# A change to a kernel

A Trainium2 kernel in Tile. Each change is traced through the code before it is run; then its result is given, and at the end why.

## The inputs

From the reference program:

~~~python
D_MODEL = 1024
BATCH = 1
SEQ = 2048
DEPTH = 1
DEC_BATCH = 8
DEC_SEQ = 4
PAST_LEN = 2048
PAGE_SIZE = 128
MIX_W = D_MODEL
M_WIDTH = MIX_W // 2
M_HEADS = 4
M_DV = M_WIDTH // M_HEADS
M_DK = M_DV // 2
QK_W = 2 * M_HEADS * M_DK
CONV_W = 4
CHUNK = 128
A_WIDTH = MIX_W - M_WIDTH
A_HEADS = 8
A_HD = A_WIDTH // A_HEADS
A_KV = 2
A_GROUP = A_HEADS // A_KV
KV_W = A_KV * A_HD
WINDOW = 128
D_FF = 4 * D_MODEL
P_DIM = 256
PROJ_W = QK_W + 2 * M_WIDTH + 2 * M_HEADS + A_WIDTH + 2 * KV_W
EPS = 1e-6
kernel_name = "hymba_mlstm_swa_sink_decode_step"
F32 = jnp.float32
_drawn_inputs = setup_inputs
def setup_inputs(seed: int = 0) -> dict:
    key = jax.random.key(seed)
    ks = jax.random.split(key, 26)
    def nrm(k, shape, s):
        return jax.random.normal(k, shape, F32) * s
    def gain(k, width):
        return 1.0 + 0.1 * jax.random.normal(k, (DEPTH, width), F32)
    b_i = nrm(ks[0], (DEPTH, M_HEADS), 0.1)
    b_f = 3.0 + nrm(ks[1], (DEPTH, M_HEADS), 0.5)
    return {
        'x_prompt': nrm(ks[2], (BATCH, SEQ, D_MODEL), 1.0),
        'x_sample': nrm(ks[3], (DEC_BATCH, DEC_SEQ, D_MODEL), 1.0),
        'p_prompt': nrm(ks[4], (DEPTH, BATCH, SEQ, P_DIM), 1.0),
        'p_sample': nrm(ks[5], (DEPTH, DEC_BATCH, DEC_SEQ, P_DIM), 1.0),
        'state_mlstm_c': nrm(ks[6], (DEPTH, DEC_BATCH, M_HEADS, M_DK, M_DV), 0.5),
        'state_mlstm_n': nrm(ks[7], (DEPTH, DEC_BATCH, M_HEADS, M_DK), 1.0),
        'state_mlstm_m': nrm(ks[8], (DEPTH, DEC_BATCH, M_HEADS), 1.0),
        'state_mlstm_conv': nrm(ks[9], (DEPTH, DEC_BATCH, CONV_W - 1, QK_W), 1.0),
        'cache_swa_k': nrm(ks[10], (DEPTH, DEC_BATCH, WINDOW, A_KV, A_HD), 1.0),
        'cache_swa_v': nrm(ks[11], (DEPTH, DEC_BATCH, WINDOW, A_KV, A_HD), 1.0),
        'norm_mix_pre': gain(ks[12], D_MODEL),
        'w_in': nrm(ks[13], (DEPTH, D_MODEL, PROJ_W), D_MODEL ** -0.5),
        'b_gates': jnp.concatenate([b_i, b_f], axis=-1),
        'conv_w': nrm(ks[14], (DEPTH, CONV_W, QK_W), CONV_W ** -0.5),
        'mlstm_norm': gain(ks[15], M_WIDTH),
        'attn_sinks': nrm(ks[16], (DEPTH, A_HEADS), 1.0),
        'attn_norm': gain(ks[17], A_WIDTH),
        'w_out': nrm(ks[18], (DEPTH, MIX_W, D_MODEL), MIX_W ** -0.5),
        'norm_mix_post': gain(ks[19], D_MODEL),
        'norm_ffn_pre': gain(ks[20], D_MODEL),
        'w_up': nrm(ks[21], (DEPTH, D_MODEL, D_FF), D_MODEL ** -0.5),
        'w_down': nrm(ks[22], (DEPTH, D_FF, D_MODEL), D_FF ** -0.5),
        'norm_ffn_post': gain(ks[23], D_MODEL),
        'w_pgate': nrm(ks[24], (DEPTH, D_MODEL, D_MODEL), D_MODEL ** -0.5),
        'w_pproj': nrm(ks[25], (DEPTH, P_DIM, D_MODEL), P_DIM ** -0.5),
    }
def setup_inputs(seed=0):
    import zlib
    import numpy as np
    out = dict(_drawn_inputs(seed))
    spreads = {}
    factors = {}
    for name, (base, spread) in spreads.items():
        noise = np.random.default_rng([zlib.crc32(name.encode()), seed]).standard_normal(out[name].shape)
        drawn = base * np.exp(spread * noise) if base else spread * noise
        out[name] = __import__('jax').numpy.asarray(drawn.astype(out[name].dtype))
    for name, factor in factors.items():
        out[name] = (out[name] * factor).astype(out[name].dtype)
    return out
~~~

## The kernel

This version passes the check below. Parts that the changes do not touch are left out, as marked.

~~~python
from contextlib import ExitStack
import numpy as np
import concourse.bass as bass
import concourse.tile as tile
from concourse import mybir
from concourse._compat import with_exitstack
F32 = mybir.dt.float32
F32R = mybir.dt.float32r
BF16 = mybir.dt.bfloat16
AF = mybir.ActivationFunctionType
ALU = mybir.AluOpType
PSUM = bass.MemoryType.PSUM
DRAM = bass.MemoryType.DRAM
P = 128
D = 1024
SEQ = 2048
NB = SEQ // P
KT = D // P
DB = 8
DT = 4
NS = DB * DT
MH = 4
MK = 64
MV = 128
AH = 8
AD = 64
WIN = 128
FF = 4096
PD = 256
EPS = 1e-6
BIG = 1e30
O_QK, O_V, O_O, O_G, O_QA, O_KA, O_VA = 0, 512, 1024, 1536, 1544, 2056, 2184
CHUNKS = ((0, 1, 2), (3, 4, 5), (6, 7, 8), (9, 10, 11), (12, 13), (14, 15))
GROUPS = (
    ((0, 1, 2), (3, 4, 5)),
    ((6, 7, 8), (9, 10, 11)),
    ((12, 13), (14, 15)),
)
CMAX = 3
HS = NS // 2
UW = CMAX * P
WT = 528
FS = 2
QB = 5
SPACE = 6.0
MPACE = 3.0
GBUF = 2
UENG = "d", "d", "ppp", "ppp", "", "p", "pp"
FAST = 4, 2, 2
TSP = 1.4
WBUF = 5
WIDE = 4
DECW = 20.0
DECF = 1.0
UPW = 7.0, 7.0
UPS = 2.8, 3.5
XTW = 2.5, 2.5
XTS = 2.8, 2.8
LBUF = 3
MIXW = 6.0
LODVE = 2
# ... lines 62 to 67 stand in the diff
    t = np.arange(P)[None, :]
    mask = np.where(s <= t, 0.0, BIG).astype(np.float32)
    bt = np.arange(NS)
    ok = (bt[:, None] // DT == bt[None, :] // DT) & (bt[:, None] <= bt[None, :])
    masks = np.zeros((P, NS), np.float32)
    masks[:NS] = np.where(ok, 0.0, BIG)
    q = np.arange(P)[:, None] + WIN
    k = np.arange(2 * WIN)[None, :]
    d = q - k
    bias = np.zeros((P, 4, 2 * WIN), np.float32)
    for j in range(4):
        bias[:, j] = np.where((d >= 0) & (d <= WIN), -(2.0 ** -(j + 1)) * d, -BIG)
    row = np.arange(P)
    rg, rb, rt = row // NS, (row % NS) // DT, row % DT
    kb = np.concatenate([np.repeat(np.arange(DB), WIN), np.repeat(np.arange(DB), DT)])
    kp = np.concatenate([np.tile(np.arange(WIN), DB), WIN + np.tile(np.arange(DT), DB)])
    ds_ = rt[:, None] + WIN - kp[None, :]
    valid = (rb[:, None] == kb[None, :]) & (ds_ >= 0) & (ds_ <= WIN)
    slope = 2.0 ** -(rg + 1.0)
    bias_s = np.where(valid, -slope[:, None] * ds_, -BIG).astype(np.float32)
    sel4 = np.zeros((P, MH, P), np.float32)
    for h in range(MH):
        sel4[h, h, :] = 1.0
    selp = np.zeros((P, 2, P), np.float32)
    for h in range(MH):
        selp[h, h // 2, (h % 2) * MK : (h % 2) * MK + MK] = 1.0
    sels = np.zeros((P, DB // 2, P), np.float32)
    for b in range(DB):
        sels[b, b // 2, (b % 2) * MK : (b % 2) * MK + MK] = 1.0
    bmask = np.zeros((P, DB), np.float32)
    bmask[:NS] = (bt[:, None] // DT == np.arange(DB)[None, :])
    qmask = np.zeros((P, DB // 2, NS), np.float32)
    for kt in range(DB // 2):
        for e in range(2):
            qmask[e * MK : (e + 1) * MK, kt, :] = (bt // DT == 2 * kt + e)[None, :]
    a = np.concatenate([ident, mask, selp.reshape(P, -1), bias.reshape(P, -1)], axis=1)
    b = np.concatenate(
        [masks, sel4[:, :, :NS].reshape(P, -1), sels.reshape(P, -1), bmask, qmask.reshape(P, -1), bias_s], axis=1
    )
    return np.ascontiguousarray(a, np.float32), np.ascontiguousarray(b, np.float32)
def bc(ap, axis, n):
    v = ap.unsqueeze(axis)
    shape = list(v.shape)
    shape[axis] = n
    return v.broadcast_to(tuple(shape))
class Flow:
    def __init__(self, tc):
        self.tc, self.pe, self.t, self.sides = tc, tc.nc.tensor, 0.0, []
    def issue(self, ins, out, x, passes):
        self.tc.keep_in_program_order(ins)
        n = 1
        for d in list(out.shape)[1:]:
            n *= d
        us = max(0.107, passes * n / 2400.0)
        self.t += us / 2 if out.shape[0] == 64 and passes == 4 else us
    def matmul(self, out, lhsT, rhs, start, stop):
        ins = self.pe.matmul(out, lhsT, rhs, start=start, stop=stop)
# ... lines 125 to 127 left out
    def side(self):
        s = Side()
        self.sides.append(s)
        return s
    def step(self, s):
        while s.gens:
            try:
                s.ready = self.t + next(s.gens[0])
# ... lines 136 to 138 left out
    def tick(self):
        for s in self.sides:
            if s.gens and s.ready <= self.t:
                self.step(s)
    def wait(self, us):
        end = self.t + us
        while self.t < end:
            r = [s.ready for s in self.sides if s.gens]
# ... lines 147 to 149 left out
                return
            self.t = max(self.t, t)
            self.tick()
    def drain(self, s):
        while s.gens:
            if s.ready > self.t:
                self.wait(s.ready - self.t)
            self.step(s)
class Side:
    def __init__(self):
        self.gens, self.ready = [], 0.0
    def add(self, gen):
        self.gens.append(gen)
@with_exitstack
def hybrid_layer(ctx: ExitStack, tc: tile.TileContext, A, O):
    nc = tc.nc
    act, dve, pool = nc.scalar, nc.vector, nc.gpsimd
    pe = Flow(tc)
    swa, mls, tsp = pe.side(), pe.side(), pe.side()
    dma = nc.sync.dma_start
    xp = A["x_prompt"].rearrange("b t d -> (b t) d")
    xs = A["x_sample"].rearrange("b t d -> (b t) d")
    pp_in = A["p_prompt"].rearrange("l b t d -> (l b t) d")
    ps_in = A["p_sample"].rearrange("l b t d -> (l b t) d")
    w_in = A["w_in"].rearrange("l k n -> (l k) n")
    w_out = A["w_out"].rearrange("l k n -> (l k) n")
    w_up = A["w_up"].rearrange("l k n -> (l k) n")
    w_down = A["w_down"].rearrange("l k n -> (l k) n")
    w_pg = A["w_pgate"].rearrange("l k n -> (l k) n")
    w_pp = A["w_pproj"].rearrange("l k n -> (l k) n")
    y_p = O[0].rearrange("b t d -> (b t) d")
    y_s = O[1].rearrange("b t d -> (b t) d")
    const = ctx.enter_context(tc.tile_pool(name="const", bufs=1))
    dram = ctx.enter_context(tc.tile_pool(name="dram", bufs=1, space=DRAM))
    ps_mm = ctx.enter_context(tc.tile_pool(name="ps_mm", bufs=3, space=PSUM))
    ps_s = ctx.enter_context(tc.tile_pool(name="ps_s", bufs=2, space=PSUM))
    ps_m = ctx.enter_context(tc.tile_pool(name="ps_m", bufs=2, space=PSUM))
    ps_o = ctx.enter_context(tc.tile_pool(name="ps_o", bufs=1, space=PSUM))
    def psum(pool_, nm):
        return pool_.tile([P, 512], F32, tag="ps", name=nm)
    def split(hi, lo, src):
        act.copy(hi, src)
        dve.tensor_tensor(lo, src, hi.bitcast(F32), ALU.subtract)
    def split_gain(hi, lo, src, g):
        n = src.shape[2]
        t = jp.tile([P, 4, P], F32, tag="g", name="g" + tname(), bufs=GBUF)[: src.shape[0], : src.shape[1], :n]
        dve.tensor_tensor(t, src, bc(g, 2, n), ALU.mult)
        act.copy(hi, t)
        dve.tensor_tensor(lo, t, hi.bitcast(F32), ALU.subtract)
    names = iter(range(10**6))
    tname = lambda: str(next(names))
    turns = 0
    def weng():
        nonlocal turns
        turns += 1
        return dve if turns % LODVE == 0 else pool
    def wsplit(hi, lo, src, eng=None):
# ... lines 207 to 340 stand in the diff
    xpool = es_proj.enter_context(tc.tile_pool(name="xpool", bufs=3))
    xq = {}
    def load_x(src, n, nm):
        x = xpool.tile([P, D], F32, tag="x", name=nm)
        dma(x[:n], src)
        return x
    xq[0] = load_x(xp[0:P, :], P, "x0")
    nca = A["const_a"].shape[1]
    ident = const.tile([P, P], F32, name="ident")
    dma(ident, A["const_a"][:, 0:P])
    nhalf = const.tile([P, 1], F32, name="nhalf")
    pool.memset(nhalf, -0.5)
    ones = const.tile([P, 1], F32, name="ones")
    pool.memset(ones, 1.0)
    rsa = const.tile([P, NB], F32, name="rsa")
    rq = const.tile([P, NB + 1, 2], F32, name="rq")
    prow = const.tile([32, P], F32, name="prow")
    pcol = const.tile([P, 32], F32, name="pcol")
    g_ffn = [pcol[:, k : k + 4] for k in (0, 4)]
    g_mix = [pcol[:, k : k + 4] for k in (8, 12)]
    cw = [[pcol[:, 16 + j * 4 + m : 17 + j * 4 + m] for j in range(4)] for m in range(4)]
    bi = const.tile([MH, 2], F32, name="bi")
    sink = const.tile([P, AH], F32, name="sink")
    def parameters():
        dma(prow[0:8], A["norm_ffn_pre"].rearrange("l (k p) -> (l k) p", p=P))
        dma(prow[8:12], A["mlstm_norm"].rearrange("l (k p) -> (l k) p", p=P))
        for s in range(2):
            dma(prow[12:16, s * AD : (s + 1) * AD], A["attn_norm"][:, s * 256 : (s + 1) * 256].rearrange("l (j d) -> (l j) d", d=AD))
        dma(prow[16:32], A["conv_w"].rearrange("l j (k p) -> (l j k) p", p=P))
        dma(bi[:, 0:1], A["b_gates"][:, 0:MH].rearrange("l h -> h l"))
        dma(bi[:, 1:2], A["b_gates"][:, MH : 2 * MH].rearrange("l h -> h l"))
        dma(sink, A["attn_sinks"][0:1, :].broadcast_to((P, AH)))
        yield 5.0
        pcp = psum(ps_m, "pcp")
        pe.transpose(pcp[:, 0:32], prow, ident[:32, :32])
        dve.tensor_copy(pcol[:, 0:16], pcp[:, 0:16])
        dve.tensor_scalar(pcol[:, 16:32], pcp[:, 16:32], 0.5, None, ALU.mult)
    def row_rstd(x, n, dim, tag, nm):
        t = small.tile([P, 3], F32, tag="rs" + tag, name=nm + "t")
        junk = jp.tile([P, D], BF16, tag="j", name=nm + "j", bufs=2)
        act.activation(junk[:n, :dim], x, AF.Square, accum_out=t[:n, 0:1])
        dve.tensor_scalar(t[:n, 1:2], t[:n, 0:1], 1.0 / dim, EPS, ALU.mult, ALU.add)
        pool.tensor_tensor(t[:n, 2:3], t[:n, 1:2], nhalf[:n], ALU.pow)
        return t[:, 2:3]
    class Chunk:
        def __init__(self, pool_, nm):
            self.h, self.l = (
                [pool_.tile([P, KT // 2, UW], F32R, tag=f"{t}{e}", name=f"{nm}{t}{e}") for e in range(2)]
                for t in "hl"
            )
        def at(self, k, c):
            return self.h[k // 4][:, k % 4, c], self.l[k // 4][:, k % 4, c]
        def part(self, e, c):
            return self.h[e][:, :, c], self.l[e][:, :, c]
    def transpose_split(src, hi, lo, pool_, nm, g=None):
        n = src.shape[1] // P
        v = psum(pool_, nm + "t")[:, : n * P].rearrange("p (k t) -> p k t", k=n)
# ... lines 398 to 403 left out
    def transpose_split_s(src, st, nk, pool_, nm, g=None):
# ... lines 405 to 423 left out
    yd = [[dram.tile([P, 512], F32, name=f"yd{b}{e}") for e in range(2)] for b in range(NB)]
    yds = [dram.tile([NS, 512], F32, name=f"yds{e}") for e in range(2)]
    x1d = [dram.tile([P, D], F32, name=f"x1d{b}") for b in range(NB)]
    x1ds = dram.tile([NS, D], F32, name="x1ds")
    es1 = ExitStack()
    keep = es1.enter_context(tc.tile_pool(name="keep", bufs=1, side="right"))
    cst = keep.tile([P, nca - P], F32, name="cst")
# ... lines 431 to 433 left out
    gpre = keep.tile([P, D], F32, name="gpre")
    dma(gpre, A["norm_mix_pre"][0:1, :].broadcast_to((P, D)))
    zsd = dram.tile([NS, 2312], F32, name="zsd")
    Z_V, Z_O, Z_QK, Z_QA, Z_G, Z_KA, Z_VA = 0, 512, 1024, 1536, 2048, 2056, 2184
    hist0 = keep.tile([P, 4, 3], F32, name="hist0")
    pool.memset(hist0, 0.0)
    zero = keep.tile([MH, P], F32, name="zero")
    pool.memset(zero, 0.0)
    pm = es1.enter_context(tc.tile_pool(name="pm", bufs=1, side="right"))
    sm = es1.enter_context(tc.tile_pool(name="sm", bufs=2, side="right"))
    es0 = ExitStack()
    pw = es0.enter_context(tc.tile_pool(name="pw", bufs=1, side="right"))
    sw = es0.enter_context(tc.tile_pool(name="sw", bufs=2, side="right"))
    cv_pool = es_proj.enter_context(tc.tile_pool(name="cv", bufs=2))
# ... lines 448 to 468 left out
    def transpose_x(x, blocks, i, e, pool_):
        hs = slice(e * 512, e * 512 + 512)
        c = slice(i * P, (i + 1) * P)
        transpose_split(xq[blocks[i]][:, hs], *x.part(e, c), pool_, f"x{blocks[i]}{e}")
    def project(ci, blocks):
# ... lines 474 to 479 left out
        cols = lambda i: slice(i * P, (i + 1) * P)
        def samp(w, n, zoff, nm):
            ps = psum(ps_mm, "sp" + nm)
            for k in range(KT):
                mm2s(ps[:, :n], stS[:, k], w(k), k == 0, k == KT - 1)
# ... lines 485 to 490 left out
        wg = by2(ring.take(4))
# ... lines 492 to 499 left out
        def window_keys(i):
            b = blocks[i]
            kd = pw.tile([P, 2, 2, AD], F32, tag="kd", name=f"kd{b}", bufs=2)
# ... lines 503 to 508 left out
        def gates_values(i):
            b = blocks[i]
            ps = psum(ps_mm, f"gv{b}")
            for k in range(KT):
                mm3(ps[:, :264], x.at(k, cols(i)), wg(k), k == 0, k == KT - 1)
# ... lines 514 to 516 left out
            r["gv"].append(gv)
# ... lines 518 to 529 left out
        if sample:
            stS = keep.tile([P, KT, 2 * NS], F32R, name="stS")
            transpose_split_s(xq["s"], stS, KT, ps_mm, "xs")
# ... lines 533 to 540 left out
        for half in range(2):
            wa = by2(ring.take(4))
            for m in (2 * half, 2 * half + 1):
                ps = psum(ps_mm, f"qa{ci}{m}")
                ms = slice((m % 2) * P, (m % 2 + 1) * P)
                for k in range(KT):
                    w = [t[:, ms] for t in wa(k)]
                    mm3(ps[:, :W], w, x.at(k, slice(0, W)), k == 0, k == KT - 1)
# ... lines 549 to 552 left out
                for s in range(2):
                    src = ps[s * AD : (s + 1) * AD, :W]
                    sc = 0.125 if s == 0 else 2.0
                    act.mul(t[:AD, s, :W], src, sc)
                    dve.scalar_tensor_tensor(t[AD:, s, :W], src, sc, t[:AD, s, :W].bitcast(F32), ALU.mult, ALU.subtract)
                r["qa"].append(t)
                if m == 0:
                    gates(ci, blocks, r)
                elif m <= nb:
# ... lines 562 to 571 left out
        for half in range(2):
            wq = by2(ring.take(4))
            for m in (2 * half, 2 * half + 1):
                ps = psum(ps_mm, f"qk{ci}{m}")
                ms = slice((m % 2) * P, (m % 2 + 1) * P)
                for k in range(KT):
                    w = [t[:, ms] for t in wq(k)]
                    mm3(ps[:, :W], w, x.at(k, slice(0, W)), k == 0, k == KT - 1)
# ... lines 580 to 596 left out
                r["qk"].append(t)
# ... lines 598 to 600 left out
        for nm, zoff in (("v", Z_V), ("o", Z_O)):
# ... lines 602 to 605 left out
            for k in range(KT):
                ((h, l),) = ring.take()
                for i in range(nb):
                    mm3(pss[i], x.at(k, cols(i)), (h[:, :512], l[:, :512]), k == 0, k == KT - 1)
                    if k < KT - 1:
                        pe.tick()
                if sample:
                    if k == 0:
                        psS = psum(ps_mm, "sp" + nm)
                    mm2s(psS, stS[:, k], (h[:, :512], l[:, :512]), k == 0, k == KT - 1)
# ... lines 616 to 623 left out
            for i, b in enumerate(blocks):
# ... lines 625 to 634 left out
                r[nm].append(t)
# ... lines 636 to 640 left out
    def gate_logs(fx, t1):
# ... lines 642 to 644 left out
        dve.scalar_tensor_tensor(fx, fx, 0.0, t1, ALU.min, ALU.subtract)
# ... lines 646 to 658 left out
    def gate_scans(ci, blocks, r):
# ... lines 660 to 670 left out
        for i in range(nb):
            c = slice(i * P, (i + 1) * P)
            dve.tensor_tensor_scan(bt[:, c], lf[:, c], zero, 0.0, ALU.add, ALU.add)
        dve.tensor_tensor(R[:, 0, :W], R[:, 0, :W], bt[:, :W], ALU.subtract)
        for i in range(nb):
            c = slice(i * P, (i + 1) * P)
# ... lines 677 to 682 left out
        dve.tensor_tensor(b3(R[:, 1, :W]), bc(mp[:, 0:nb], 2, P), Mv, ALU.subtract)
        dve.scalar_tensor_tensor(R[:, 2, :W], bt[:, :W], -1.0, Mt[:, :W], ALU.mult, ALU.subtract)
        dve.tensor_tensor(b3(R[:, 3, :W]), b3(R[:, 0, :W]), Mv[:, :, P - 1 : P].broadcast_to((MH, nb, P)), ALU.subtract)
        mbd = dram.tile([MH, CMAX * P], F32, tag="mbd", name=f"mbd{ci}", bufs=2)
# ... lines 687 to 713 left out
    def mlstm_finish(num, e_col, sig, y, n, nm):
# ... lines 715 to 725 left out
        for h in range(MH):
            c = slice(h * MV, (h + 1) * MV)
            dve.scalar_tensor_tensor(y[:n, c], num[:n, h, 0:MV], t[:n, 20 + h : 21 + h], sig[:n, c], ALU.mult, ALU.mult)
    def mlstm_chunk(r, blocks):
        nonlocal C
        qk, col = r["qk"], r["col"]
        rows = lambda h: slice((h % 2) * MK, (h % 2) * MK + MK)
# ... lines 733 to 742 left out
        def finish():
            if todo and len(r.get("o", ())) == len(blocks):
# ... lines 745 to 750 left out
        for i, b in enumerate(blocks):
            c = slice(i * P, (i + 1) * P)
# ... lines 753 to 764 left out
            for h in range(MH):
                pe.matmul(pS[h % 2][:, h // 2], qk[2 + h // 2][rows(h), c], qk[h // 2][rows(h), c], start=True, stop=True)
# ... lines 767 to 775 left out
            if C is not None:
                pX = [psum(ps_m, f"mX{b}{p}").rearrange("p (h t) -> p h t", h=2) for p in range(2)]
                for h in range(MH):
                    pe.matmul(pX[h % 2][:, h // 2, :130], qk[h // 2][rows(h), c], C[rows(h), h // 2], start=True, stop=True)
# ... lines 780 to 793 left out
            for h in range(MH):
                pe.matmul(pU[rows(h), h // 2, :130], kw[:, h], v[:, h], start=True, stop=True)
# ... lines 796 to 804 left out
            todo.append((i, num))
# ... lines 806 to 810 left out
    def swa_chunk(r, blocks):
# ... lines 812 to 815 left out
        def scores(i, j):
# ... lines 817 to 821 left out
            ks = slice(i * P + lo, i * P + 2 * P)
# ... lines 823 to 853 left out
        def values(i, j):
# ... lines 855 to 858 left out
            for k in range(k0, 2):
                vw = r["gv"][i] if k else prev["va"]
                for s in range(2):
                    vs = slice(136 + s * AD, 136 + (s + 1) * AD)
                    pe.matmul(pO[s * AD : (s + 1) * AD, j], vw[:, vs], pt[:, s, k], start=k == k0, stop=k == 1)
# ... lines 864 to 873 left out
            sums.append((i, ss))
# ... lines 875 to 892 left out
    def decode_mlstm(sp):
# ... lines 894 to 906 left out
        for out, cache, off in ((12, "cache_swa_k", Z_KA), (13, "cache_swa_v", Z_VA)):
# ... lines 908 to 910 left out
            dma(oc[:, WIN - DT : WIN, :], zsd[:, off : off + 128].rearrange("(b t) c -> b t c", t=DT))
# ... lines 912 to 945 left out
        dve.scalar_tensor_tensor(R[:, 0], pg[:MH, 0:NS], bi[:, 0:1], bt, ALU.add, ALU.subtract)
# ... lines 947 to 952 left out
        dve.tensor_tensor(v3(R[:, 1]), bc(mps, 2, DT), v3(Mt), ALU.subtract)
        dve.scalar_tensor_tensor(R[:, 2], bt, -1.0, Mt, ALU.mult, ALU.subtract)
        dve.tensor_tensor(v3(R[:, 3]), v3(R[:, 0]), v3(Mt)[:, :, DT - 1 : DT].broadcast_to((MH, DB, DT)), ALU.subtract)
# ... lines 956 to 981 left out
        rows = lambda h: slice((h % 2) * MK, (h % 2) * MK + MK)
        pS = [psum(ps_s, f"dpS{e}")[:NS, : 2 * NS].rearrange("p (h t) -> p h t", h=2) for e in range(2)]
        for h in range(MH):
            pe.matmul(pS[h % 2][:, h // 2], qk[rows(h), 2 + h // 2], qk[rows(h), h // 2], start=True, stop=True)
# ... lines 986 to 1021 left out
        for e in range(2):
            er = slice(e * MK, (e + 1) * MK)
# ... lines 1024 to 1062 left out
        for e in range(2):
            er = slice(e * MK, (e + 1) * MK)
# ... lines 1065 to 1067 left out
    def decode_swa(sp):
# ... lines 1069 to 1086 left out
        qv = pq3[:AD, 0:256].rearrange("p (h t) -> p h t", h=AH)
        for h in range(AH):
            o = (h % 4) * 128 + (h // 4) * 64
            pe.transpose(qv[:, h], zqa[:, o : o + AD], ident[:NS, :NS])
        qt = sp.tile([AD, 2, P], F32, name="sqt")
        act.mul(qt[:, 0], pq3[:AD, 0:128], 0.125)
        act.mul(qt[:, 1], pq3[:AD, 128:256], 2.0)
        yield 1.5
        for kv in range(2):
            kts = sp.tile([AD, nk], F32, tag="skts", name=f"skts{kv}", bufs=1)
            for g in range(0, DB, 4):
                pk = psum(ps_s, f"dpk{kv}{g}")
                for b in range(4):
                    pe.transpose(pk[:AD, b * P : (b + 1) * P], kc[:, g + b, kv * AD : (kv + 1) * AD], ident)
                act.copy(kts[:, g * P : (g + 4) * P], pk[:AD, :])
                yield 1.0
            pk = psum(ps_s, f"dpkn{kv}")
            pe.transpose(pk[:AD, 0:NS], zkv[:, kv * AD : (kv + 1) * AD], ident[:NS, :NS])
            act.copy(kts[:, DB * P : nk], pk[:AD, 0:NS])
# ... lines 1106 to 1108 left out
            for q, (a, n) in enumerate(((0, 512), (512, 512), (1024, NS))):
# ... lines 1110 to 1140 left out
            for b in range(DB):
                pe.matmul(pO[:, 0:AD], pts[:, b], vc[:, b, kv * AD : (kv + 1) * AD], start=b == 0, stop=False)
            pe.matmul(pO[:, 0:AD], pts[:NS, 8], zkv[:, 128 + kv * AD : 128 + (kv + 1) * AD], start=False, stop=True)
            for g in range(4):
                rw = slice(g * NS, (g + 1) * NS)
                o = (g * 2 + kv) * AD
                act.activation(y[:, o : o + AD], pO[rw, 0:AD], AF.Copy, scale=t[rw, 7:8])
# ... lines 1148 to 1151 left out
    def decode():
        yield DECW
        for dec in (decode_mlstm, decode_swa):
            with tc.tile_pool(name=dec.__name__, bufs=1, side="right", reuse_waits="tile") as sp:
                for us in dec(sp):
                    yield DECF * us
    for ci, blocks in enumerate(CHUNKS):
# ... lines 1159 to 1165 left out
    tpB = es2.enter_context(tc.tile_pool(name="tpB", bufs=1, reuse_waits="tile"))
    fpA = es2.enter_context(tc.tile_pool(name="fpA", bufs=3, reuse_waits="tile"))
    fpB = es2.enter_context(tc.tile_pool(name="fpB", bufs=3, reuse_waits="tile"))
    gp = es2.enter_context(tc.tile_pool(name="gp", bufs=1, reuse_waits="tile"))
    es_lp = ExitStack()
    lp = es_lp.enter_context(tc.tile_pool(name="lp", bufs=LBUF, reuse_waits="tile"))
    def open_lp():
        nonlocal es_lp, lp
        es_lp = ExitStack()
        lp = es_lp.enter_context(tc.tile_pool(name="lp", bufs=LBUF, side="right", reuse_waits="tile"))
# ... lines 1176 to 1180 left out
    def load(src, n, nm):
        t = lp.tile([P, D], F32, tag="ld", name=nm)
        dma(t[:n], src)
        return t
    ms = {}
    def finished(b, half, g, scale):
        n, nm = tok(b)
# ... lines 1188 to 1192 left out
        eng = (pool, dve)[half]
        eng.tensor_tensor(v, v, g[:n, half * 512 : half * 512 + 512], ALU.mult)
    def residual(b, rs, x):
        n, nm = tok(b)
        for half in range(2):
            hs = slice(half * 512, half * 512 + 512)
            dve.scalar_tensor_tensor(f[b][:n, hs], f[b][:n, hs], rs, x[:n, hs], ALU.mult, ALU.add)
    def rstd(b):
        n, nm = tok(b)
# ... lines 1202 to 1207 left out
    cols = lambda i: slice(i * P, (i + 1) * P)
# ... lines 1209 to 1215 left out
    def post_mix(b, src, x1dst):
        n, nm = tok(b)
        i = NB if b == "s" else b
        x = load(src, n, f"xr{nm}")
# ... lines 1220 to 1227 left out
    def mix_load(gi, ci, c, sample):
        x = yt[ci] = chunk_tile(ci, f"yt{gi}{ci}")
        sample = sample and ci == 0
        if sample:
            yt["s"] = sp2.tile([P, KT, 2 * NS], F32R, tag="s", name="sy2")
        todo = [(i, b, lp.tile([P, D], F32, tag="ld", name=f"y_{b}"), yd[b]) for i, b in enumerate(c)]
        if sample:
            todo.append((None, "s", lp.tile([P, D], F32, tag="ld", name="y_s"), yds))
        for i, b, t, src in todo:
            for e in range(2):
                dma(t[: src[e].shape[0], e * 512 : e * 512 + 512], src[e])
        yield MIXW
        for i, b, t, _ in todo:
# ... lines 1241 to 1248 left out
    def mix_mm(gi, ci, c, sample):
# ... lines 1250 to 1256 left out
        for half in range(2):
            hs = slice(half * 512, half * 512 + 512)
            for e in range(2):
                pss = [psum(ps_mm, f"mo{half}{e}{b}") for b in c]
                for k in range(4 * e, 4 * e + 4, 2):
                    w = [[t[:, :512] for t in w] for w in ring.take(2)]
# ... lines 1263 to 1266 left out
                    if sample:
                        if k == 0:
                            psS = psum(ps_o, f"mo{half}s")
                        for j in range(2):
                            mm2s(psS, sy[:, k + j], w[j], k + j == 0, k + j == KT - 1)
                for i, b in enumerate(c):
                    if e == 0:
                        act.copy(f[b][:, hs], pss[i])
                    else:
                        dve.scalar_tensor_tensor(f[b][:, hs], pss[i], rsa[:, b : b + 1], f[b][:, hs], ALU.mult, ALU.add)
                        finished(b, half, gpost, 1.0 / 32)
            if sample:
                join_s(f["s"][:NS, hs], psS, 512, f"mo{half}")
                finished("s", half, gpost, 1.0 / 32)
    def mix_post(gi, ci, c, sample):
# ... lines 1282 to 1287 left out
        for i, b in enumerate(c):
# ... lines 1289 to 1291 left out
        if sample:
            pt = psum(ps_m, f"ut{ci}st")
            v = pt[:, : KT * NS].rearrange("p (k t) -> p k t", k=KT)
            for k in range(KT):
                pe.transpose(v[:, k], f["s"][:NS, k * P : (k + 1) * P], ident[:NS, :NS])
            so = len(c) * P
            for g in range(2):
                split_gain(*x.part(g, slice(so, so + HS)), v[:, 4 * g : 4 * g + 4, (1 - ci) * HS : (2 - ci) * HS], g_ffn[g])
# ... lines 1300 to 1304 left out
    for e in range(2):
        er = slice(e * MK, (e + 1) * MK)
# ... lines 1307 to 1318 left out
    hp = es2.enter_context(tc.tile_pool(name="hp", bufs=5, reuse_waits="tile"))
    wp = es2.enter_context(tc.tile_pool(name="wp", bufs=WBUF, reuse_waits="tile"))
    sp2 = es2.enter_context(tc.tile_pool(name="sp2", bufs=2, reuse_waits="tile"))
# ... lines 1322 to 1324 left out
    def mlp(gi, chunks, sample):
        nonlocal gffn
        gffn = gain(A["norm_ffn_post"], f"gffn{gi}")
        G = f"{gi}"
        if sample:
            f["t"] = es2.enter_context(tc.tile_pool(name="ft", bufs=1, reuse_waits="tile")).tile(
                [P, KT, len(chunks[1]) * P + NS], F32, name="ft"
            )
        def up(s, ci, wu, hid):
# ... lines 1334 to 1336 left out
            for ft in range(FS):
                nm = f"{G}{s}{ci}{ft}"
                fs_ = slice(ft * P, (ft + 1) * P)
                ps = psum(ps_mm, "up" + nm)
                for k in range(KT):
                    w = [t[:, k % 2, fs_] for t in wu[k // 2]]
                    mm3(ps[:, :W], w, x.at(k, slice(0, W)), k == 0, k == KT - 1)
# ... lines 1344 to 1347 left out
        def hidden(s, ci, ft, t, src, hid):
            nm, W = f"{G}{s}{ci}{ft}", t.shape[1]
            act.activation(t, src, AF.Relu)
            act.square(t, t)
            hid[ci, ft] = [hp.tile([P, UW], F32R, tag=f"h{e}", name=f"h{e}{nm}") for e in "hl"]
# ... lines 1353 to 1356 left out
        def temp(nm, n):
            return ring.wide.tile([P, KT // 2, 2 * P], F32, tag="w", name=f"{nm}{G}")[:, :, :n]
        def sums():
            nonlocal X
            W = len(chunks[0]) * P + (HS if sample else 0)
            B = [[[y[:, :, :W] for y in ut[ci].part(e, slice(0, W))] for e in range(2)] for ci in range(2)]
            T = [[tp.tile([P, KT // 2, W], F32R, name=f"t{i}{e}{G}") for e in "hl"] for i in range(3)]
            n = W // 2
            for q in range(2):
                c = slice(q * n, (q + 1) * n)
                (b11, b21), (b12, b22) = [[[y[:, :, c].bitcast(F32) for y in b] for b in B[ci]] for ci in range(2)]
                t1, t2, t4 = [temp(f"ts{i}{q}", n) for i in range(3)]
                dve.tensor_tensor(t1, b12[0], b11[0], ALU.subtract)
                yield TSP
                dve.tensor_tensor(t4, b12[1], b11[1], ALU.subtract)
# ... lines 1372 to 1374 left out
                dve.tensor_tensor(t2, b22[0], t1, ALU.subtract)
# ... lines 1376 to 1378 left out
                dve.tensor_tensor(t4, b21[0], t2, ALU.subtract)
# ... lines 1380 to 1382 left out
                for i in (1, 0, 2):
# ... lines 1384 to 1386 left out
                    dve.tensor_tensor(l, t, h.bitcast(F32), ALU.subtract)
                    yield TSP
            X = [*B[0], T[1], B[1][0], T[2], T[0], B[1][1]]
        def last_sum():
            n = X[3][0].shape[2] // 2
            for q in range(2):
                c = slice(q * n, (q + 1) * n)
# ... lines 1394 to 1396 left out
                dve.tensor_tensor(t, b22[0], b12[0], ALU.subtract)
                dve.tensor_tensor(t3, b22[1], b12[1], ALU.subtract)
                dve.tensor_tensor(t3, t3, t, ALU.add)
                act.copy(h, t3)
                dve.tensor_tensor(l, t3, h.bitcast(F32), ALU.subtract)
        def up_both(s, X, hid):
            W = X[0][0].shape[2]
            nm = f"{G}{s}"
            turn = iter(X)
            def product(n):
                ps = psum(ps_s, f"up{nm}{n}")[:, :W]
                w, x = ring.take()[0], next(turn)
                for k in range(4):
                    mm3(ps, [t[:, k] for t in w], [t[:, k] for t in x], k == 0, k == 3)
                    pe.tick()
                return ps
            t = [wp.tile([P, UW], F32, tag="re", name=f"re{nm}{n}")[:, :W] for n in range(4)]
            add = lambda out, a, b: dve.tensor_tensor(out, a, b, ALU.add)
            act.copy(t[0], product(1))
            add(t[1], product(2), t[0])
            hidden(s, 0, 0, t[1], t[1], hid)
            add(t[0], product(6), t[0])
            add(t[2], product(7), t[0])
            add(t[3], product(4), t[2])
            hidden(s, 0, 1, t[3], t[3], hid)
            ps = product(5)
# ... lines 1423 to 1425 left out
            add(t[0], product(3), t[0])
            hidden(s, 1, 0, t[0], t[0], hid)
        def accumulate(s, ci, names, w, x, out, hid):
            ps = {}
            def mm(i, ft):
                if ft == 0:
                    ps[i] = psum(ps_mm, f"dn{G}{s}{names[i]}")[:, : out(i).shape[1]]
                mm3(ps[i], w(i, ft), x(i, ft), ft == 0, ft == FS - 1)
                pe.tick()
            ahead = 3 if s == 0 else 1
            for i0 in range(0, len(names), ahead):
                part = range(i0, min(i0 + ahead, len(names)))
                for ft in range(FS):
                    for i in part:
                        mm(i, ft)
                        if ft == FS - 1:
# ... lines 1442 to 1463 left out
        def down_weights():
            return [[t[:, :512] for t in w] for w in ring.take(FS)]
        X = None
        for s in range(STEPS):
            hid = {}
            fast = s >= FAST[gi]
            if not fast:
                wu = ring.take(4)
# ... lines 1472 to 1480 left out
            if s == FAST[gi] - 1:
# ... lines 1482 to 1484 left out
                tp = es_t.enter_context(tc.tile_pool(name="tp", bufs=1, side="right", reuse_waits="tile"))
                ring.wide = es_t.enter_context(tc.tile_pool(name="wide", bufs=WIDE, side="right", reuse_waits="tile"))
# ... lines 1487 to 1504 left out
    def post_ffn(b, x1src):
        n, nm = tok(b)
        i = NB if b == "s" else b
        x = load(x1src, n, f"x1_{nm}")
# ... lines 1509 to 1511 left out
    def finish(b, half, pg, pv, n, nm):
        hs = slice(half * 512, half * 512 + 512)
# ... lines 1514 to 1517 left out
        dve.scalar_tensor_tensor(o[:n], t[:n], 0.5, f[b][:n, hs], ALU.mult, ALU.add)
        dst = y_s[:, hs] if b == "s" else y_p[b * P : (b + 1) * P, hs]
        dma(dst, o[:n])
    def gate_post(gi, ci, c, sample):
        x = xt[ci] = chunk_tile(ci, f"xt{gi}{ci}")
        sample = sample and ci == 1
        if sample:
            yield 1.0
            for i, b in enumerate((*c, "s")):
                n, nm = tok(b)
                for half in range(2):
                    hs = slice(half * 512, half * 512 + 512)
# ... lines 1530 to 1532 left out
                    act.copy(f[b][:n, hs], pt[:n])
# ... lines 1534 to 1540 left out
        for i, b in enumerate(c):
# ... lines 1542 to 1544 left out
        if sample:
            xt["s"] = sp2.tile([P, KT, 2 * NS], F32R, tag="s", name="sx2")
            transpose_split_s(f["s"], xt["s"], KT, ps_m, "xts")
    def gate_embed(gi, ci, c, sample):
# ... lines 1549 to 1552 left out
        for i, b in enumerate(c):
# ... lines 1554 to 1562 left out
    def gate_mm(gi, ci, c, sample, ready):
        banks = (ps_s, ps_s, ps_o)
        sample = sample and ci == 1
        for half in range(2):
            hs = slice(half * 512, half * 512 + 512)
            ph, pl = xt["p", ci]
            pvs, jv = [], None
            def embed():
                nonlocal jv
                pvs.extend(psum(banks[i], f"pv{half}{b}") for i, b in enumerate(c))
                w = [[t[:, :512] for t in w] for w in ring.take(2)]
# ... lines 1574 to 1585 left out
            if half == 0:
                ready()
                x = xt[ci]
            pgs = [psum(ps_mm, f"pg{half}{b}") for b in c]
            for k in range(0, KT, 2):
                if k == 4 and not pvs:
                    embed()
                w = [[t[:, :512] for t in w] for w in ring.take(2)]
                for i in range(len(c)):
                    for e in range(2):
                        mm3(pgs[i], x.at(k + e, cols(i)), w[e], k + e == 0, k + e == KT - 1)
                        pe.tick()
                if sample:
                    if k == 0:
                        pgS = psum(ps_m, f"pg{half}s")
                    for e in range(2):
                        mm2s(pgS, xt["s"][:, k + e], w[e], k + e == 0, k + e == KT - 1)
            for i, b in enumerate(c):
# ... lines 1604 to 1608 left out
    for gi, chunks in enumerate(GROUPS):
        sample = gi == len(GROUPS) - 1
        part = [(gi, ci, c, sample) for ci, c in enumerate(chunks)]
# ... lines 1612 to 1621 left out
        for ci in mlp(gi, chunks, sample):
            if ci == 0:
                es_gw = ExitStack()
                gw = es_gw.enter_context(tc.tile_pool(name="gw", bufs=2, reuse_waits="tile"))
# ... lines 1626 to 1639 left out
_INS = [
    "x_prompt", "x_sample", "p_prompt", "p_sample", "state_mlstm_c", "state_mlstm_n", "state_mlstm_m",
    "state_mlstm_conv", "cache_swa_k", "cache_swa_v", "norm_mix_pre", "w_in", "b_gates", "conv_w",
    "mlstm_norm", "attn_sinks", "attn_norm", "w_out", "norm_mix_post", "norm_ffn_pre", "w_up", "w_down",
# ... lines 1644 to 1650 left out
def kernel(**inputs):
# ... lines 1652 to 1658 left out
    for name, a in named.items():
        arrays[f"in_{name}_dram"] = a
        ins[name] = nc.dram_tensor(f"in_{name}_dram", a.shape, mybir.dt.from_np(a.dtype), kind="ExternalInput").ap()
    outs = [
        nc.dram_tensor(f"out_{i}_dram", shape, F32, kind="ExternalOutput").ap() for i, shape in enumerate(_OUTS)
# ... lines 1664 to 1668 left out
~~~

## The check

Each version is built for the chip and then run in the instruction-level simulator with its race detector on. The run must end, and the outputs must be finite and agree with the reference within bounds. A version can fail by a data race, a semaphore race, a deadlock, NaN or inf, wrong values, a read of memory that it has not written, or a refusal by the build. The simulator fills memory that was never written with NaN and refuses most reads of bytes that still belong to an earlier tile. Tile gives a tile its slot at its first write; tiles of one tag take their slots in the order in which the code first writes them, while other ready work may be reordered; a deadlock over slots is found when the kernel is built.

## Change 1, to the kernel above

~~~diff
--- before.py
+++ after.py
@@ -62,6 +62,7 @@
 STEPS = FF // (FS * P)
 LOOK = 0
 LOOKR = 0
+PAIRS = 9
 def shape_constants():
     ident = np.eye(P, dtype=np.float32)
     s = np.arange(P)[:, None]
@@ -207,134 +208,155 @@
         act.copy(hi, src)
         (eng or weng()).tensor_tensor(lo, src, hi.bitcast(F32), ALU.subtract)
     class Ring:
-        def __init__(self, es, nm, raws, pairs):
+        def __init__(self, es, nm, pairs):
             self.nm = nm
-            self.raw = es.enter_context(tc.tile_pool(name=nm + "raw", bufs=raws))
             self.pair = es.enter_context(tc.tile_pool(name=nm + "pair", bufs=pairs))
             self.n = 0
-            self.plan, self.ready = None, []
-        def product(self, i, src):
-            if i == 0:
-                self.n += 1
-                self.blocks = []
-                for e in range(2):
-                    t = self.wide.tile([P, KT // 2, 2 * P], F32, tag="w", name=f"{self.nm}b{self.n}{e}")
-                    dma(t, src[e * 512 : (e + 1) * 512].rearrange("(k p) n -> p k n", p=P))
-                    self.blocks += [t[:, :, :P], t[:, :, P:]]
-            a11, a21, a12, a22 = self.blocks
-            eng = iter([dve if e == "d" else pool for e in UENG[i]])
-            if i == 2:
-                next(eng).tensor_tensor(a21, a21, a22, ALU.add)
-                next(eng).tensor_tensor(a11, a21, a11, ALU.subtract)
-            elif i == 3:
-                self.last = self.block(a22, next(eng))
-                next(eng).tensor_tensor(a22, a22, a11, ALU.subtract)
-            elif i == 4:
-                return self.last
-            elif i == 6:
-                next(eng).tensor_tensor(a12, a12, a11, ALU.subtract)
-            return self.block((a11, a12, a11, a22, None, a21, a12)[i], next(eng))
-        def block(self, src, eng):
+            self.plan, self.ready, self.kept, self.uses = None, [], {}, {}
+        def tile(self, n):
             self.n += 1
-            v = []
-            for t in "hl":
-                t = self.pair.tile([P, WT], F32R, tag=t, name=f"{self.nm}{t}{self.n}")
-                v.append(t[:, :512].rearrange("p (k n) -> p k n", k=4))
-            wsplit(*v, src, eng)
-            return v
+            return self.pair.tile([P, 2, WT], F32R, tag="w", name=f"{self.nm}{self.n}")[:, :, :n]
+        def get(self, key, n, make):
+            t = self.tile(n)
+            if key in self.kept:
+                dma(t, self.kept[key])
+            else:
+                make(t[:, 1].bitcast(F32), t[:, 0], t[:, 1])
+                if self.uses[key] > 1:
+                    self.kept[key] = dram.tile([P, 2, n], F32R, name=f"{self.nm}k{self.n}")
+                    dma(self.kept[key], t)
+            return t[:, 0], t[:, 1]
+        def product(self, key, i, src):
+            def make(raw, h, l):
+                if i == 0:
+                    self.blocks = []
+                    for e in range(2):
+                        t = self.wide.tile([P, KT // 2, 2 * P], F32, tag="w", name=f"{self.nm}b{self.n}{e}")
+                        dma(t, src[e * 512 : (e + 1) * 512].rearrange("(k p) n -> p k n", p=P))
+                        self.blocks += [t[:, :, :P], t[:, :, P:]]
+                a11, a21, a12, a22 = self.blocks
+                eng = iter([dve if e == "d" else pool for e in UENG[i]])
+                h, l = [v.rearrange("p (k n) -> p k n", k=4) for v in (h, l)]
+                if i == 2:
+                    next(eng).tensor_tensor(a21, a21, a22, ALU.add)
+                    next(eng).tensor_tensor(a11, a21, a11, ALU.subtract)
+                elif i == 3:
+                    self.last = self.tile(512)
+                    wsplit(*[self.last[:, e].rearrange("p (k n) -> p k n", k=4) for e in range(2)], a22, next(eng))
+                    next(eng).tensor_tensor(a22, a22, a11, ALU.subtract)
+                elif i == 6:
+                    next(eng).tensor_tensor(a12, a12, a11, ALU.subtract)
+                wsplit(h, l, (a11, a12, a11, a22, None, a21, a12)[i], next(eng))
+            if i == 4 and key not in self.kept:
+                t = self.last
+                if self.uses[key] > 1:
+                    self.kept[key] = dram.tile([P, 2, 512], F32R, name=f"{self.nm}k{self.n}l")
+                    dma(self.kept[key], t)
+                v = t[:, 0], t[:, 1]
+            else:
+                v = self.get(key, 512, make)
+            return [t.rearrange("p (k n) -> p k n", k=4) for t in v]
+        def set_plan(self, plan):
+            plan = list(plan)
+            for key, _ in plan:
+                self.uses[key] = self.uses.get(key, 0) + 1
+            self.plan = iter(plan)
         def take(self, n=1):
             while len(self.ready) < n + (LOOK if n > 2 else LOOKR):
-                make = next(self.plan, None)
+                key, make = next(self.plan, (None, None))
                 if make is None:
                     break
-                self.ready.append(make())
+                self.ready.append(make(key))
             out, self.ready = self.ready[:n], self.ready[n:]
             return out
-        def tiles(self):
-            self.n += 1
-            r = self.raw.tile([P, WT], F32, tag="r", name=f"{self.nm}r{self.n}")
-            h = self.pair.tile([P, WT], F32R, tag="h", name=f"{self.nm}h{self.n}")
-            l = self.pair.tile([P, WT], F32R, tag="l", name=f"{self.nm}l{self.n}")
-            return r, h, l
-        def row(self, src, n):
-            r, h, l = self.tiles()
-            dma(r[:, :n], src)
-            wsplit(h[:, :n], l[:, :n], r[:, :n])
-            return h, l
-        def heads(self, src, j, n):
-            r, h, l = self.tiles()
-            for s in range(2):
-                o = s * 256 + j * AD
-                dma(r[s * AD : (s + 1) * AD, :n], src[o : o + AD])
-            wsplit(h[:, :n], l[:, :n], r[:, :n])
-            return h, l
-        def multi(self, srcs, kn, n):
-            r, h, l = self.tiles()
-            v = [t[:, : kn * n].rearrange("p (k n) -> p k n", k=kn) for t in (r, h, l)]
-            for off, w, s in srcs:
-                dma(v[0][:, :, off : off + w], s)
-            wsplit(h[:, : kn * n], l[:, : kn * n], r[:, : kn * n])
-            return v[1], v[2]
-        def pairs(self, segs):
-            r, h, l = self.tiles()
-            v = r[:, :512].rearrange("p (k n) -> p k n", k=2)
-            for off, src in segs:
-                dma(v[:, :, off : off + 128], src)
-            rv = r[:, :512].rearrange("p (k s j c) -> p k s j c", k=2, s=2, j=2)
-            hv, lv = (t[:, :512].rearrange("p (k j s c) -> p k j s c", k=2, s=2, j=2) for t in (h, l))
-            for s in range(2):
-                wsplit(hv[:, :, :, s], lv[:, :, :, s], rv[:, :, s])
-            return [t[:, :512].rearrange("p (k n) -> p k n", k=2) for t in (h, l)]
+        def row(self, key, src, n):
+            def make(raw, h, l):
+                dma(raw, src)
+                wsplit(h, l, raw)
+            return self.get(key, n, make)
+        def heads(self, key, src, j, n):
+            def make(raw, h, l):
+                for s in range(2):
+                    o = s * 256 + j * AD
+                    dma(raw[s * AD : (s + 1) * AD], src[o : o + AD])
+                wsplit(h, l, raw)
+            return self.get(key, n, make)
+        def multi(self, key, srcs, kn, n):
+            three = lambda v: v.rearrange("p (k n) -> p k n", k=kn)
+            def make(raw, h, l):
+                for off, w, s in srcs:
+                    dma(three(raw)[:, :, off : off + w], s)
+                wsplit(h, l, raw)
+            return [three(v) for v in self.get(key, kn * n, make)]
+        def pairs(self, key, segs):
+            def make(raw, h, l):
+                v = raw.rearrange("p (k j s c) -> p k j s c", k=2, j=2, s=2)
+                for s, src in enumerate(segs):
+                    for k in range(2):
+                        dma(v[:, k, :, s], src[:, k].rearrange("p (j c) -> p j c", j=2))
+                wsplit(h, l, raw)
+            return [v.rearrange("p (k n) -> p k n", k=2) for v in self.get(key, 512, make)]
     small = ctx.enter_context(tc.tile_pool(name="small", bufs=6))
-    ring = Ring(ctx, "w", 5, 7)
+    ring = Ring(ctx, "w", PAIRS)
     def rows2(k, o, n):
         return w_in[k * P : (k + 2) * P, o : o + n].rearrange("(k p) n -> p k n", p=P)
     def plan():
         pairs = range(0, KT, 2)
         for _ in CHUNKS:
             for k in pairs:
-                yield lambda: ring.multi([(0, 8, rows2(k, O_G, 8)), (8, 256, rows2(k, O_KA, 256))], 2, 264)
+                yield ("g", k), lambda key: ring.multi(
+                    key, [(0, 8, rows2(key[1], O_G, 8)), (8, 256, rows2(key[1], O_KA, 256))], 2, 264
+                )
             for half in range(2):
                 for k in pairs:
-                    o = O_QA + half * 128
-                    yield lambda: ring.pairs([(s * 128, rows2(k, o + s * 256, 128)) for s in range(2)])
+                    yield ("a", k, O_QA + half * 128), lambda key: ring.pairs(
+                        key, [rows2(key[1], key[2] + s * 256, 128) for s in range(2)]
+                    )
             for half in range(2):
                 for k in pairs:
-                    yield lambda: ring.multi([(0, 256, rows2(k, O_QK + half * 256, 256))], 2, 256)
+                    yield ("q", k, O_QK + half * 256), lambda key: ring.multi(key, [(0, 256, rows2(*key[1:], 256))], 2, 256)
             for off in (O_V, O_O):
                 for k in range(KT):
-                    yield lambda: ring.row(w_in[k * P : (k + 1) * P, off : off + 512], 512)
+                    yield ("v", k, off), lambda key: ring.row(
+                        key, w_in[key[1] * P : (key[1] + 1) * P, key[2] : key[2] + 512], 512
+                    )
+        def row(w, k, half):
+            src = w[k * P : (k + 1) * P, half * 512 : half * 512 + 512]
+            return (w.tensor.name, k, half), lambda key: ring.row(key, src, 512)
+        def heads(k, half):
+            src = w_out[512:1024, half * 512 : half * 512 + 512]
+            return ("heads", k, half), lambda key: ring.heads(key, src, k, 512)
+        def product(s, i):
+            return ("p", s, i), lambda key: ring.product(key, i, w_up[:, s * FS * P : (s + 1) * FS * P])
+        def two(s, q):
+            rows = w_up[q * P : (q + 2) * P, s * FS * P : (s + 1) * FS * P].rearrange("(k p) n -> p k n", p=P)
+            return ("u", s, q), lambda key: ring.multi(key, [(0, FS * P, rows)], 2, FS * P)
         for gi in range(len(GROUPS)):
             for ci in range(2):
                 for half in range(2):
-                    hs = slice(half * 512, half * 512 + 512)
                     for k in range(4):
-                        yield lambda: ring.row(w_out[k * P : (k + 1) * P, hs], 512)
+                        yield row(w_out, k, half)
                     for k in range(4):
-                        yield lambda: ring.heads(w_out[512:1024, hs], k, 512)
+                        yield heads(k, half)
             for s in range(STEPS):
-                src = w_up[:, s * FS * P : (s + 1) * FS * P]
                 if s >= FAST[gi]:
                     for i in range(7):
-                        yield lambda: ring.product(i, src)
+                        yield product(s, i)
                 else:
                     for q in pairs:
-                        rows = src[q * P : (q + 2) * P].rearrange("(k p) n -> p k n", p=P)
-                        yield lambda: ring.multi([(0, FS * P, rows)], 2, FS * P)
+                        yield two(s, q)
                 for half in (0, 1, 0, 1) if s == 0 else (0, 1):
-                    hs = slice(half * 512, half * 512 + 512)
                     for k in range(s * FS, (s + 1) * FS):
-                        yield lambda: ring.row(w_down[k * P : (k + 1) * P, hs], 512)
+                        yield row(w_down, k, half)
             for ci in range(2):
                 for half in range(2):
-                    hs = slice(half * 512, half * 512 + 512)
                     embed = 0 if half == 0 and ci == 0 else 4
                     for k in range(KT):
                         if k == embed:
                             for e in range(2):
-                                yield lambda: ring.row(w_pp[e * P : (e + 1) * P, hs], 512)
-                        yield lambda: ring.row(w_pg[k * P : (k + 1) * P, hs], 512)
-    ring.plan = plan()
+                                yield row(w_pp, e, half)
+                        yield row(w_pg, k, half)
+    ring.set_plan(plan())
     tpA = ctx.enter_context(tc.tile_pool(name="tpA", bufs=1))
     jp = ctx.enter_context(tc.tile_pool(name="jp", bufs=1))
     es_proj = ExitStack()
~~~

### Trace

1. Hunks in order.
- Hunk 1 adds `PAIRS = 9`.
- Hunk 2, `Ring`: the raw pool (tag r, 5 slots) and the tags h and l (7 slots each) give way to one tag "w" in pool wpair, holding tiles `[P, 2, WT]` F32R, 9 slots. Plane 0 is hi and plane 1 is lo, also used as raw.
- `get` adds DRAM tiles `wk{n}` and moves whole split tiles by `dma` in both directions. `product`, `row`, `heads`, `multi` and `pairs` become `make` closures.
- `set_plan` counts uses per key, and `take` passes the key to each maker.
- `plan()` yields (key, maker) pairs.

2. Space. Before: 5 x 2112 = 10560 bytes of raw, plus 2 x 7 x 2112 = 29568 of pairs, 40128 in all. After: one tile is 2 x 528 x 4 = 4224 bytes, and nine make 38016. The footprint shrinks by 2112 bytes per partition, so SBUF space is no concern.

3. Does `set_plan` see the right keys? It lists the generator once. For the "g" family, k = 0, 2, 4, 6 over six CHUNKS gives four keys with six uses each. For "a", key[2] is 1544 or 1672; for "q", it is 0 or 256; for "v", it is 512 or 1024.
The makers run after the generator is exhausted, so a late-bound loop variable would be wrong. The CHUNKS lambdas read only `key[1]` and `key[2]`, while `row`, `heads`, `product` and `two` are functions whose arguments bind per call. Binding is right: `rows2(*key[1:], 256)` for ("q", 2, 256) is rows2(2, 256, 256).

4. Could two different sources share a key? `row` uses the tensor name, k and half, so w_out, w_down, w_pg and w_pp differ. `heads` has its own prefix. ("u", s, q) and ("p", s, i) are separate. No collision.

5. Layout of `pairs`. Formerly raw was k s j c and the split permuted it to k j s c. Now `v[:, k, :, s]` is [P, 2, 64] and receives `src[:, k]` viewed as [P, 2, 64], for s, k in {0, 1}. Four DMAs fill 4 x 128 = 512 columns, so raw is complete and already k j s c. The values match.

6. In-place split. `wsplit(h, l, raw)` runs `act.copy(h, raw)` and then `tensor_tensor(l, raw, h.bitcast(F32), ALU.subtract)`, with l and raw the same bytes and the same pattern. Each element is read at the address it is written to. The copy reads raw before the subtraction overwrites it, a write-after-read pair that Tile tracks. Both SBUF inputs start at partition 0. This holds.

7. Product sequence. FAST = 4, 2, 2 and STEPS = 16: products for s = 2 and 3 have two uses, for s = 4 to 15 three.
At i = 3, `get` calls `self.tile` (say n = 50), then `make` calls `self.tile(512)` (n = 51) and writes `self.last` before t. Slots go by first write, so last comes first, then t; neither waits on the other with nine slots.
DRAM names are wk51 for i = 3 and wk51l for i = 4, which are distinct.
In group 1, s = 2 has nothing kept, so i = 0 rebuilds `self.blocks`. At s = 4 all seven keys are kept and no block is touched.

8. Slot pressure. The largest printed take is 4 with LOOK = 0, against nine slots. The store adds one reader per tile, which finishes after the split and depends on no later tile. No cycle appears in the printed lines.

9. Is the DRAM copy written before it is read? In `get` the store `dma(self.kept[key], t)` is issued at first use, and `dma(t, self.kept[key])` at a later one. One queue does not order a DMA's write before a later DMA's read of the same bytes, but the kept buffer is a Tile DRAM tile, so the dependency is tracked. The stored region [P, 2, n] is fully written: for n = 528, `t` is sliced to n in both planes.

10. Are these DMAs legal for their engine? `dma = nc.sync.dma_start`, so it is HWDGE. Operands of the store: source t is F32R, destination `dram.tile([P, 2, n], F32R, ...)` is F32R. Operands of the reload: source F32R in DRAM, destination the F32R SBUF tile.
The Trainium skill (DMA: Bandwidth & Descriptors) says a float32r source is read as float32, so a float32r destination always casts. It says too that a cast during DMA belongs to SWDGE (GpSimd) only, and that this is enforced at build time. Equal declared dtypes therefore do not help: the destination is float32r and the issuer is SP.
The raw loads avoid this through `t[:, 1].bitcast(F32)`. The store and the reload carry no bitcast.

11. Is that line reached? First trip: `ring.take(4)` in `project` pulls ("g", 0), and `get` finds it not kept. `make` issues the raw loads and the split, then `self.uses[("g", 0)]` is 6 > 1, so `dma(self.kept[key], t)` is issued with an F32R destination. It is reached unconditionally in the first chunk, while the kernel is being traced. The same applies to the i = 4 store and to every reload.

12. Could the old code have contained such a DMA and passed? In the printed lines every DMA destination is F32, the raw tiles, wide tiles, `lp` tiles and x tiles among them. F32R tiles are written only by engines there. Nothing closes the suspicion.

13. Weighing. Keys, layout, slots, in-place split and names all hold. The certain fault is the SP-issued DMA into a float32r destination, met at the first kept weight before any simulation. Forecast: the build refuses the kernel at that `dma_start`. What remains of doubt is whether the builder treats float32r to float32r as no cast, which the skill's wording denies.

Verdict before the run: the build refuses it (chance of passing: 7 in 100).

### Result

The version was refused by the build.

~~~text
ValueError: only gpsimd can initiate dmas that cast (dtypes that differ, or float32r to float32r), but attempted to cast in_=AP(tensor=Tile(name='w1_184', shape=VecI64([128, 2, 528]), dtype=dt.float32r, base_partition=0, manual_sbuf_range=None, manual_base_name=None, donated_from=None), offset=0, ap=[[1056, 128], [528, 2], [1, 528]], const_val=None, runtime_checks=(), dep_tracking_offset=None) to out=AP(tensor=Tile(name='wk1_189', shape=VecI64([128, 2, 528]), dtype=dt.float32r, base_partition=0, manual_sbuf_range=None, manual_base_name=None, donated_from=None), offset=0, ap=[[1056, 128], [528, 2], [1, 528]], const_val=None, runtime_checks=(), dep_tracking_offset=None)
  line 269, in take: self.ready.append(make(key))
  line 307, in <lambda>: yield ("g", k), lambda key: ring.multi(
  line 290, in multi: return [three(v) for v in self.get(key, kn * n, make)]
  line 227, in get: dma(self.kept[key], t)
~~~

## Trying a fix

Steps 10 and 11 found this fault. The message's w1_184, [128, 2, 528] float32r, is the first "g" tile, and wk1_189 is its DRAM copy, refused at `dma(self.kept[key], t)`, line 227. The i = 4 store and the reload repeat the slip.

~~~diff
--- before.py
+++ after.py
@@ -220,10 +220,10 @@
             t = self.tile(n)
             if key in self.kept:
-                dma(t, self.kept[key])
+                pool.dma_start(t, self.kept[key])
             else:
                 make(t[:, 1].bitcast(F32), t[:, 0], t[:, 1])
                 if self.uses[key] > 1:
-                    self.kept[key] = dram.tile([P, 2, n], F32R, name=f"{self.nm}k{self.n}")
-                    dma(self.kept[key], t)
+                    self.kept[key] = dram.tile([P, 2, n], F32, name=f"{self.nm}k{self.n}")
+                    dma(self.kept[key], t.bitcast(F32))
             return t[:, 0], t[:, 1]
         def product(self, key, i, src):
@@ -251,6 +251,6 @@
                 t = self.last
                 if self.uses[key] > 1:
-                    self.kept[key] = dram.tile([P, 2, 512], F32R, name=f"{self.nm}k{self.n}l")
-                    dma(self.kept[key], t)
+                    self.kept[key] = dram.tile([P, 2, 512], F32, name=f"{self.nm}k{self.n}l")
+                    dma(self.kept[key], t.bitcast(F32))
                 v = t[:, 0], t[:, 1]
             else:
~~~

Both stores now move F32 to F32 from the sync queue. The reload casts F32 to F32R from gpsimd, the engine the message allows, and so still writes the matmul operands as F32R. Values already rounded should survive that cast unchanged. Tile counts and space stay as they were. The new risks are the reloads' place in the Pool queue among the splits, a slot wait there, and faults that the early refusal hid. Chance of passing: 73 in 100.

The patched version was refused by the build.

~~~text
DOES NOT COMPILE: [INTERNAL_ERROR] [NCC_INLA001] Unhandled exception with message: === BIR verification failed ===
Reason: Instruction output is consumed by FP32r matmult I-257 but is not rounded to FP32r
Instruction: I-185
Opcode: DMACopy
Instruction Source: (DMACopy: I-185)Source Kernel "kernel:"File "kernel.py",line 288
Output index: 0
Argument AP:
Access Pattern: [[1056,128],[264,2],[1,8]]
Offset: 528
Memory Location: {w1_184}@SB<0,18848>(128x4224)#Internal DebugInfo: <w1_184||[128, 2, 528]>
[cut]
~~~

### A second try, on top of the first

The first fault is gone: the build now passes tracing, and a second fault that it hid shows. I-185 is the DMA in `multi` (line 288) that writes the 8 gate columns of two k blocks, pattern [264,2],[1,8], at offset 528, which is plane 1 of w1_184. `get` hands that plane over as raw through `make(t[:, 1].bitcast(F32), t[:, 0], t[:, 1])`. The DMA's output is therefore plain F32 in a location that FP32r matmult I-257 reads, and the verifier asks for rounded writers, although the split overwrites the plane later. The message is cut after that. `row`, `heads` and `pairs` share this line. Rounding the load would spoil lo, so raw needs its own F32 tile. One slot of 2112 bytes beside 9 x 4224 gives 40128, the old total.

~~~diff
--- before.py
+++ after.py
@@ -211,4 +211,5 @@
         def __init__(self, es, nm, pairs):
             self.nm = nm
+            self.raw = es.enter_context(tc.tile_pool(name=nm + "raw", bufs=1))
             self.pair = es.enter_context(tc.tile_pool(name=nm + "pair", bufs=pairs))
             self.n = 0
@@ -222,5 +223,8 @@
                 pool.dma_start(t, self.kept[key])
             else:
-                make(t[:, 1].bitcast(F32), t[:, 0], t[:, 1])
+                raw = None
+                if key[0] != "p":
+                    raw = self.raw.tile([P, WT], F32, tag="r", name=f"{self.nm}r{self.n}")[:, :n]
+                make(raw, t[:, 0], t[:, 1])
                 if self.uses[key] > 1:
                     self.kept[key] = dram.tile([P, 2, n], F32, name=f"{self.nm}k{self.n}")
~~~

Every engine write into a w tile now has an F32R output, and the raw loads land in F32 tiles that no matmul reads. The reload from gpsimd also has an F32R output, which the verifier should accept as rounded; that is the main doubt. Space equals the old 40128 bytes. One raw slot makes each load wait for the previous split, which depends on no later load, so no cycle is expected. Products take no raw tile. Chance of passing: 72 in 100.

The patched version passed the check.

The run confirms that both faults are gone: the verifier accepts the reloads issued by gpsimd and the separate raw tile. It compares no other slot count, and the patched version was not run on a chip. The patch cures the faults and keeps the DRAM round trip and `PAIRS = 9`. It gives up raw data inside the pair tile and the 2112 bytes saved; one raw slot, formerly five, limits loads ahead of their splits.

## Why change 1 failed

Two rules of the build decide the case.

The first is about who may cast. Only gpsimd may start a DMA that casts, and float32r to float32r counts as one; the Trainium skill (DMA: Bandwidth & Descriptors) agrees. `dma` is `nc.sync.dma_start`. Before the change the printed `dma` calls that load weights wrote F32 tiles, and no weight went back to DRAM.

The second is about who may write what a float32r matmul reads. Here the verifier refused a producer whose output is not rounded to FP32r: it counted the raw load into plane 1, although the split overwrites that plane before the matmul. Program order and right values do not satisfy it. Before the change `tiles` gave raw an F32 tile of its own, and only the split wrote h and l.

The reload from gpsimd meets both rules, since its output is F32R. The stores may stay on sync as F32 to F32: a DRAM copy is no matmul operand.

On a chip. The build refuses this version, so no program exists and nothing reaches a chip.

The trace in hindsight. The forecast of the build's refusal was right. Step 10 decided it, by setting the F32R destination and the SP issuer against the cast rule, and step 11 showed that the first kept weight reaches the store.

The result settles the doubt left in step 13: the builder does count float32r to float32r as a cast.

Step 6 holds for the order and the values of the in-place split, but it did not ask whether a plain F32 load may write a tile that float32r matmuls read. Step 13 is therefore wrong where it counts the in-place split among the things that hold: the build refuses its raw load. The first fault hid that one until the second build. The first try's forecast named hidden faults in general, not this one.

Step 2's saving did not survive: the patched version takes as much space for raw and pairs as the kernel before the change. Step 8 rested on printed lines, with the code around the takes left out. The patched version ran with nine pair slots and one raw slot and met no deadlock. It also ran the DRAM round trip of step 9 with no race reported.

To carry over. When a change moves float32r tiles by DMA, or adds a writer to a tile that float32r matmuls read, check both rules: equal float32r dtypes still count as a cast, which only gpsimd may start, and a DMA that loads a kernel input into such a tile must itself have a float32r output, even where a later split overwrites it.
